# A change to a kernel

A Trainium2 kernel in Tile for eight cores. Each change is traced through the code before it is run; then its result is given, and at the end why.

## The inputs

From the reference program:

~~~python
D_MODEL = 1024
BATCH = 1
SEQ = 256
DEPTH = 2
DEC_BATCH = 1
DEC_SEQ = 1024
PAST_LEN = 128
N_MIXERS = 2
N_ATTN_LAYERS = (DEPTH + 1) // 2
N_CONV_LAYERS = DEPTH // 2
HEAD_DIM = 64
N_HEADS = D_MODEL // HEAD_DIM
N_KV_HEADS = 4
GROUP = N_HEADS // N_KV_HEADS
Q_DIM = N_HEADS * HEAD_DIM
KV_DIM = N_KV_HEADS * HEAD_DIM
QKV_DIM = Q_DIM + 2 * KV_DIM
Q_BLOCK = 128
GRID_W = 64
ROPE_AXIS_DIM = HEAD_DIM // 2
ROPE_THETA = 10000.0
CONV_WIDTH = 31
CONV_PAD = CONV_WIDTH // 2
FFN_DIM = ((8 * D_MODEL + 3 * 256 - 1) // (3 * 256)) * 256
RMS_EPS = 1e-6
LN_EPS = 1e-5
kernel_name = "hybrid_axial_gqa_conformer_encoder"
_first_inputs = setup_float32
_narrow_inputs = setup_float32
~~~

The reference program's inputs, by name, type and shape, before any split over the cores:

~~~text
x_prompt: bfloat16 [1, 256, 1024]
x_sample: bfloat16 [1, 1024, 1024]
attn_norm_g: bfloat16 [1, 1024]
w_qkv: bfloat16 [1, 1024, 1536]
q_norm_g: bfloat16 [1, 64]
k_norm_g: bfloat16 [1, 64]
w_o: bfloat16 [1, 1024, 1024]
conv_norm_g: bfloat16 [1, 1024]
conv_w_in: bfloat16 [1, 1024, 2048]
conv_b_in: bfloat16 [1, 2048]
dw_w: bfloat16 [1, 31, 1024]
dw_b: bfloat16 [1, 1024]
conv_ln_g: bfloat16 [1, 1024]
conv_ln_b: bfloat16 [1, 1024]
conv_w_out: bfloat16 [1, 1024, 1024]
conv_b_out: bfloat16 [1, 1024]
ffn_norm_g: bfloat16 [2, 1024]
w_gate: bfloat16 [2, 1024, 2816]
w_up: bfloat16 [2, 1024, 2816]
w_down: bfloat16 [2, 2816, 1024]
final_norm_g: bfloat16 [1024]
~~~

## The kernel

This version passes the check below. Lines that stand in the diff are not repeated here, as marked.

~~~python
from contextlib import ExitStack
import ml_dtypes
import numpy as np
import concourse.bass as bass
import concourse.tile as tile
from concourse import mybir
BF = mybir.dt.bfloat16
F32 = mybir.dt.float32
F16 = mybir.dt.float16
F32R = mybir.dt.float32r
A = mybir.AluOpType
AF = mybir.ActivationFunctionType
AX = mybir.AxisListType
ALL = ("core_a", "core_b", "hbm")
NS, NP, T = 128, 32, 160
FF = 2816
NF = FF // 128
WS = 160
WP = 64
W = WS + WP
RING = 20
def input_shard_spec():
    return {"x_prompt": (None, ALL, None), "x_sample": (None, ALL, None)}
def _rope_table():
    inv = (np.float32(10000.0) ** (-np.arange(0, 32, 2, dtype=np.float32) / np.float32(32))).astype(np.float32)
# ... lines 26 to 32 stand in the diff
            a = (row if d[p] < 32 else col) * inv[d[p] % 16]
            out[r, p, 0] = np.cos(a)
            out[r, p, 1] = np.sin(a)
    return out
def _consts():
    c = np.zeros((128, 5, 128), np.float32)
    c[:, 0, :] = np.eye(128)
    c[:, 1, :] = 1.0
    for b in range(2):
        c[64 * b : 64 * b + 64, 2, 64 * b : 64 * b + 64] = 1.0
    for m in range(128):
        if m % 32 < 16:
            c[m + 16, 3, m] = -1.0
        else:
            c[m - 16, 3, m] = 1.0
    for s in range(4):
        for k in range(8):
            if 4 * k + s < 31:
                c[4 * k + s, 4, s * 8 + k] = 1.0
        c[32 * s : 32 * s + 32, 4, 64:96] = np.eye(32)
    return c
def bc(ap, n, axis=1):
    v = ap.unsqueeze(axis)
    shp = list(v.shape)
    shp[axis] = n
    return v.broadcast_to(shp)
def kernel(tc, ins, outs):
    nc = tc.nc
    PE, DVE, ACT, POOL = nc.tensor, nc.vector, nc.scalar, nc.gpsimd
    wq_d = ins["w_qkv"][0]
    grp = [list(range(8))]
    rope_d = nc.inline_tensor(_rope_table().reshape(8, 128, 2 * T), name="rope_tab")
    const_d = nc.inline_tensor(_consts().reshape(128, 640).astype(ml_dtypes.bfloat16), name="const_tab")
    with ExitStack() as es:
        P = es.enter_context(tc.sbuf_pool(name="persist", bufs=1))
        WT = es.enter_context(tc.sbuf_pool(name="wts", bufs=1))
        PS = es.enter_context(tc.psum_pool(name="psum", bufs=8))
        at = ExitStack()
        AP_ = at.enter_context(tc.sbuf_pool(name="attn", bufs=1))
# ... lines 72 to 129 stand in the diff
                g.append(wblk(ins["w_gate"][li], 256 * i))
# ... lines 131 to 200 stand in the diff
        def qk_unit(wb, tabs, out3):
            cosg, sing, rot = tabs
            pv = bank()[:, 0 : 2 * T].rearrange("p (c t) -> p c t", t=T)
            for i in range(2):
                for k in range(8):
                    PE.matmul(pv[:, i, :], wb[:, k, 128 * i : 128 * i + 128], xn[:, k, :], start=(k == 0), stop=(k == 7))
            yield
            s2 = AW.tile([128, 2, T], F32R, name="s2", tag="s2")
            ACT.activation(s2[:], pv, AF.Square)
            mv = bank()[:, 0 : 2 * T].rearrange("p (c t) -> p c t", t=T)
            PE.matmul(mv, blkr[:], s2[:], start=True, stop=True)
# ... lines 212 to 361 stand in the diff
                for kk in range(2):
                    kv = 2 * hf + kk
                    for j in range(2):
                        PE.matmul(
                            Sp[64 * j : 64 * j + 64, 256 * kk : 256 * kk + 256],
                            QTp[64 * j : 64 * j + 64, 2 * kv : 2 * kv + 2, :],
                            (KTp if kv % 2 == j else KXp)[64 * j : 64 * j + 64, kv // 2, :, :],
                            start=True,
# ... lines 370 to 389 stand in the diff
            for kv in range(4):
                for b in range(2):
                    for j in range(2):
                        PE.matmul(
                            S[j][:, 256 * b + 64 * kv : 256 * b + 64 * kv + 64],
                            (KTp if kv % 2 == j else KXp)[64 * j : 64 * j + 64, kv // 2, 4 * b : 4 * b + 4, :],
                            QTp[64 * j : 64 * j + 64, 2 * kv : 2 * kv + 2, :],
# ... lines 397 to 409 stand in the diff
                    PE.matmul(
# ... lines 411 to 417 stand in the diff
            for kv in range(4):
                PE.transpose(tb[:].bitcast(BF)[0:64, 128 * kv : 128 * kv + 128], optok[:, kv, :], ident)
# ... lines 420 to 444 stand in the diff
        w4p = bank()
        for g in range(32):
            for s in range(4):
                PE.matmul(
                    w4p[32 * s : 32 * s + 32, 8 * g : 8 * g + 8],
                    dwr[0:31, 32 * g : 32 * g + 32],
                    sel[0:31, 8 * s : 8 * s + 8],
                    start=True,
                    stop=True,
                    tile_position=(0, 32 * s),
                )
        w4 = P.tile([128, 32, 8], BF, name="w4")
        DVE.tensor_copy(w4[:], w4p[:, 0:256].rearrange("p (g k) -> p g k", k=8))
        at.close()
        CP = es.enter_context(tc.sbuf_pool(name="conv", bufs=1, reuse_waits="tile"))
        FW = es.enter_context(tc.sbuf_pool(name="ffnw", bufs=2, reuse_waits="tile"))
        hT = CP.tile([128, NF, T], BF, name="hT")
        Wd = CP.tile([128, 32, 8, 32], BF, name="Wd", tag="Wd")
        U4 = CP.tile([128, 4, 8, W], BF, name="U4")
        ub_ = CP.tile([128, 8, W], BF, name="ubuf")
        EV = CP.tile([128, 2, 10, 4, 60], BF, name="EV")
        def proj_resid(nk, lhs, rhs, gname=None):
            for o0 in range(0, 8, 3):
                n = min(3, 8 - o0)
                pb = bank()
                for o in range(n):
                    for k in range(nk):
                        PE.matmul(pb[:, T * o : T * o + T], lhs(k, o0 + o), rhs(k), start=(k == 0), stop=(k == nk - 1))
                xv = x[:, o0 : o0 + n, :]
                DVE.tensor_tensor(xv, pb[:, 0 : T * n].rearrange("p (c t) -> p c t", t=T), xv, A.add)
                if gname is not None:
                    DVE.tensor_tensor(xg[:, o0 : o0 + n, :], xv, bc(V(gname, o0, n), T, 2), A.mult)
                ACT.activation(sq[:, o0 : o0 + n, :], xv, AF.Square)
        def norm_rstd(nm):
            ms = bank()
            for c in range(8):
                PE.matmul(ms[:, 0:T], ones, sq[:, c, :], start=(c == 0), stop=(c == 7))
            r = P.tile([128, T], F32, name=nm)
            rstd_from(ms[:, 0:T], r[:], eps6[:, 0:1])
            return r
        def ffn(wts, r, gnext):
            gb, ub, db = wts
            for f0 in range(0, NF, 3):
                n = min(3, NF - f0)
                S = [bank(), bank()]
                for gi, blks in ((0, gb), (1, ub)):
                    for f in range(n):
                        for k in range(8):
                            ff = f0 + f
                            PE.matmul(
                                S[gi][:, T * f : T * f + T],
                                blks[ff // 2][:, k, 128 * (ff % 2) : 128 * (ff % 2) + 128],
                                xg[:, k, :],
                                start=(k == 0),
                                stop=(k == 7),
                            )
                if f0 == 0:
                    r = r()
                gv = S[0][:, 0 : T * n].rearrange("p (c t) -> p c t", t=T)
                uv = S[1][:, 0 : T * n].rearrange("p (c t) -> p c t", t=T)
                tg = FW.tile([128, 3, T], F32, name="tg", tag="tg")
                sg = FW.tile([128, 3, T], BF, name="sg", tag="sg")
                tu = FW.tile([128, 3, T], BF, name="tu", tag="tu")
                DVE.tensor_tensor(tg[:, 0:n, :], gv, bc(r[:], n), A.mult)
                ACT.activation(sg[:, 0:n, :], tg[:, 0:n, :], AF.Silu)
                DVE.tensor_tensor(tu[:, 0:n, :], uv, bc(r[:], n), A.mult)
                DVE.tensor_tensor(hT[:, f0 : f0 + n, :], sg[:, 0:n, :], tu[:, 0:n, :], A.mult)
            proj_resid(
                NF,
                lambda k, o: db[o // 2][k // 8][:, k % 8, 128 * (o % 2) : 128 * (o % 2) + 128],
                lambda k: hT[:, k, :],
                gname=gnext,
            )
        proj_resid(8, lambda k, o: wo[o // 2][:, k, 128 * (o % 2) : 128 * (o % 2) + 128], lambda k: OT[:, k, :], gname="fg0")
        POOL.memset(U4[:], 0.0)
        POOL.memset(ub_[:], 0.0)
        POOL.memset(EV[:, :, 0, :, :], 0.0)
        POOL.memset(EV[:, :, 9, :, :], 0.0)
        for g in range(0, 32, 4):
            POOL.tensor_tensor(
                Wd[:, g : g + 4, :, :].rearrange("p g k c -> p (g k) c"),
                bc(rep32, 32, 1),
                w4[:, g : g + 4, :].rearrange("p g k -> p (g k)").unsqueeze(2).broadcast_to([128, 32, 32]),
                A.mult,
            )
        ffn(ffn_weights(0), lambda: norm_rstd("rstdf0"), "cg")
        ci = [wblk(ins["conv_w_in"][0], 256 * i) for i in (0, 4, 1, 5, 2, 6, 3, 7)]
        co = [wblk(ins["conv_w_out"][0], 256 * i) for i in range(4)]
        edge = CP.tile([128, 2, 4, 60], BF, name="edge")
        pid = DVE.partition_id()
        with tc.collective(replica_groups=grp, shared_outs=[EV[:]], sems=2) as cc:
            rcv = None
            for c in range(8):
                pb = bank()
                for gi in range(2):
                    wt = ci[2 * (c // 2) + gi]
                    for k in range(8):
                        PE.matmul(
                            pb[:, T * gi : T * gi + T],
                            wt[:, k, 128 * (c % 2) : 128 * (c % 2) + 128],
                            xg[:, k, :],
                            start=(k == 0),
                            stop=(k == 7),
                        )
                if c == 0:
                    rcv = norm_rstd("rstdc")
                tag = FW.tile([128, 2, T], F32, name="tag", tag="tag")
# ... lines 552 to 560 stand in the diff
                if c % 4 == 3:
                    hf = c // 4
                    hs = slice(4 * hf, 4 * hf + 4)
                    for e, o in enumerate((15, NS, WS + 15, WS + NP)):
                        POOL.tensor_copy(edge[:, hf, :, 15 * e : 15 * e + 15], ub_[:, hs, o : o + 15])
                    cc.remote_dma_broadcast_einops(
                        EV[:, hf, 1:9, :, :], edge[:, hf], remote_sem=cc.sems[hf], repeat="R p c t -> S p R c t"
                    )
            for hf in range(2):
                cc.wait_inc(cc.sems[hf], 16, acquire=[EV[:, hf]])
        for c in range(8):
            POOL.tensor_scalar(x[:, c, :], x[:, c, :], V("bo", c), None, A.add)
        for hf in range(2):
            hs = slice(4 * hf, 4 * hf + 4)
            left = EV[:, hf, bass.ds(pid, 1), :, :].rearrange("p r c t -> p (r c) t")
            right = EV[:, hf, bass.ds(pid + 2, 1), :, :].rearrange("p r c t -> p (r c) t")
            DVE.tensor_copy(ub_[:, hs, 0:15], left[:, :, 15:30])
            DVE.tensor_copy(ub_[:, hs, 15 + NS : 30 + NS], right[:, :, 0:15])
            DVE.tensor_copy(ub_[:, hs, WS : WS + 15], left[:, :, 45:60])
            DVE.tensor_copy(ub_[:, hs, WS + 15 + NP : WS + 30 + NP], right[:, :, 30:45])
            n_cp = 0
            for j in range(4):
                for s in range(4):
                    o_ = U4[32 * s : 32 * s + 32, j, hs, 0 : W - s]
                    i_ = ub_[32 * j : 32 * j + 32, hs, s:W]
                    if n_cp % 4 == 1:
                        ACT.copy(o_, i_)
                    elif n_cp % 5 == 3:
                        POOL.tensor_copy(o_, i_)
                    else:
                        DVE.tensor_copy(o_, i_)
                    n_cp += 1
        v = CP.tile([128, 8, T], BF, name="v")
        v2 = CP.tile([128, 8, T], BF, name="v2")
        st = bank()
# ... lines 596 to 602 stand in the diff
                            pb[32 * j : 32 * j + 32, lo : lo + n],
                            Wd[:, 4 * c + j, k, :],
                            U4[:, j, c, off + 4 * k : off + 4 * k + n],
                            start=(k == 0),
                            stop=(k == 7),
                            tile_position=(0, 32 * j),
                        )
            ACT.activation(v[:, c, :], pb[:, 0:T], AF.Identity, bias=V("dwb", c))
            DVE.tensor_tensor(v2[:, c, :], v[:, c, :], v[:, c, :], A.mult)
            if c > 0:
                PE.matmul(st[:, 0:T], ones, v[:, c - 1, :], start=(c == 1), stop=False)
                PE.matmul(st2[:, 0:T], ones, v2[:, c - 1, :], start=(c == 1), stop=False)
        PE.matmul(st[:, 0:T], ones, v[:, 7, :], start=False, stop=True)
        PE.matmul(st2[:, 0:T], ones, v2[:, 7, :], start=False, stop=True)
        mu = P.tile([128, T], F32, name="mu")
        var = P.tile([128, T], F32, name="var")
        DVE.tensor_scalar(mu[:], st[:, 0:T], 1.0 / 1024, None, A.mult)
        DVE.tensor_tensor(var[:], mu[:], mu[:], A.mult)
        DVE.scalar_tensor_tensor(var[:], st2[:, 0:T], 1.0 / 1024, var[:], A.mult, A.subtract)
        rstd_from(var[:], var[:], eps6[:, 1:2], scale=1.0)
        z = CP.tile([128, 8, T], BF, name="z")
        for c in range(0, 8, 2):
            d = FW.tile([128, 2, T], F32, name="d", tag="d")
            DVE.tensor_tensor(d[:], v[:, c : c + 2, :], bc(mu[:], 2), A.subtract)
            DVE.tensor_tensor(d[:], d[:], bc(var[:], 2), A.mult)
            for i in range(2):
                ACT.activation(z[:, c + i, :], d[:, i, :], AF.Silu, bias=V("lnb", c + i), scale=V("lng", c + i))
        proj_resid(8, lambda k, o: co[o // 2][:, k, 128 * (o % 2) : 128 * (o % 2) + 128], lambda k: z[:, k, :], gname="fg1")
        ffn(ffn_weights(1), lambda: norm_rstd("rstdf1"), None)
        rf = norm_rstd("rstdz")
        yT = CP.tile([128, 8, T], BF, name="yT")
        yo = CP.tile([128, 1280], BF, name="yo")
        EY = CP.tile([128, 8, 1280], BF, name="EY", tag="Wd")
        for c in range(8):
            DVE.scalar_tensor_tensor(yT[:, c, :], x[:, c, :], V("fin", c), rf[:], A.mult, A.mult)
        tp = bank()[:].bitcast(BF)[:, 0:256]
        for hf in range(2):
            tb = bank()[:].bitcast(BF)[:, 0:512]
            for c in range(4):
                cc_ = 4 * hf + c
                PE.transpose(tb[:, 128 * c : 128 * c + 128], yT[:, cc_, 0:NS], ident)
            DVE.tensor_copy(yo[:, 512 * hf : 512 * hf + 512], tb)
        for cc_ in range(8):
            q = cc_ // 2
            PE.transpose(
                tp[32 * q : 32 * q + 32, 128 * (cc_ % 2) : 128 * (cc_ % 2) + 128],
                yT[:, cc_, NS:T],
                ident,
                tile_position=(0, 32 * q),
            )
        ACT.copy(yo[:, 1024:1280], tp)
        with tc.collective(replica_groups=grp, shared_outs=[EY[:]], sems=1) as cc:
            (s1,) = cc.sems
            cc.remote_dma_broadcast_einops(EY[:], yo[:], remote_sem=s1, repeat="R p f -> S p R f")
# ... lines 657 to 666 stand in the diff
                in_=EY[32 * q : 32 * q + 32, :, 1024:1280],
            )
~~~

## The check

Each version is built for the chip and then run in the instruction-level simulator with its race detector on. The run must end, and the outputs must be finite and agree with the reference within bounds. A version can fail by a data race, a semaphore race, a deadlock, NaN or inf, wrong values, a read of memory that it has not written, or a refusal by the build. The simulator fills memory that was never written with NaN and refuses most reads of bytes that still belong to an earlier tile. Tile gives a tile its slot at its first write; tiles of one tag take their slots in the order in which the code first writes them, while other ready work may be reordered; a deadlock over slots is found when the kernel is built.

## Change 1, to the kernel above

~~~diff
--- before.py
+++ after.py
@@ -26,7 +26,8 @@
     out = np.zeros((8, 128, 2, T), np.float32)
     d = np.arange(128) % 64
     for r in range(8):
-        tok = np.concatenate([128 * r + np.arange(NS), 32 * r + np.arange(NP)])
+        loc = np.concatenate([np.arange(15, 113), np.arange(15), np.arange(113, 128)])
+        tok = np.concatenate([128 * r + loc, 32 * r + np.arange(NP)])
         row = (tok // 64).astype(np.float32)
         col = (tok % 64).astype(np.float32)
         for p in range(128):
@@ -72,58 +73,71 @@
         AW = at.enter_context(tc.sbuf_pool(name="attnw", bufs=2))
         def bank():
             return PS.tile([128, 512], F32, name="bk", tag="bk", bufs=8)
-        def wblk(src, c0, k0=0, nk=8):
+        def wblk(src, c0, k0=0, nk=8, gate=None):
             t = WT.tile([128, 8, 256], BF, name="wb", tag="wb", bufs=RING)
-            nc.sync.dma_start(
-                out=t[:, 0:nk, :], in_=src[128 * k0 : 128 * (k0 + nk), c0 : c0 + 256].rearrange("(k p) c -> p k c", p=128)
-            )
+            if gate is not None:
+                DVE.tensor_copy(t[0:1, 0, 0:1], gate)
+            for a, b in ((0, nk // 2), (nk // 2, nk)):
+                nc.sync.dma_start(
+                    out=t[:, a:b, :],
+                    in_=src[128 * (k0 + a) : 128 * (k0 + b), c0 : c0 + 256].rearrange("(k p) c -> p k c", p=128),
+                )
             return t
+        warm = AP_.tile([128, 512], BF, name="warm")
+        DVE.memset(warm[:], 0.0)
+        ACT.preload_act_table_set("natural_log_exp_and_others")
+        wb_ = bank()
+        for _ in range(10):
+            PE.matmul(wb_[:], warm[:, 0:128], warm[:], start=True, stop=True)
         xs = AP_.tile([128, 1024], BF, name="xs")
         xp = AP_.tile([32, 1024], BF, name="xp")
         cst = P.tile([128, 640], BF, name="cst")
         vrA = AP_.tile([16, 128], BF, name="vrA")
         vrB = AP_.tile([96, 128], BF, name="vrB")
-        nc.sync.dma_start(out=xs[:], in_=ins["x_sample"][0])
-        nc.scalar.dma_start(out=xp[:], in_=ins["x_prompt"][0])
-        nc.scalar.dma_start(out=cst[:], in_=const_d[:, :])
         DVE.memset(vrA[:], 0.0)
         DVE.memset(vrB[:], 0.0)
-        nc.scalar.dma_start(out=vrA[0:8, :], in_=ins["attn_norm_g"][0].rearrange("(n c) -> n c", c=128))
+        nc.sync.dma_start(out=xs[0:98, :], in_=ins["x_sample"][0, 15:113, :])
+        nc.scalar.dma_start(out=cst[:], in_=const_d[:, :])
+        nc.sync.dma_start(out=xs[98:113, :], in_=ins["x_sample"][0, 0:15, :])
+        nc.scalar.dma_start(out=xp[:], in_=ins["x_prompt"][0])
+        nc.sync.dma_start(out=xs[113:128, :], in_=ins["x_sample"][0, 113:128, :])
+        nc.sync.dma_start(out=vrA[0:8, :], in_=ins["attn_norm_g"][0].rearrange("(n c) -> n c", c=128))
         for i, nm in enumerate(("q_norm_g", "k_norm_g")):
-            for h in range(2):
-                nc.scalar.dma_start(out=vrA[8 + i : 9 + i, 64 * h : 64 * h + 64], in_=ins[nm][0:1, :])
+            nc.scalar.dma_start(
+                out=vrA[8 + i : 9 + i, :].rearrange("p (h c) -> p h c", h=2), in_=bc(ins[nm][0:1, :], 2)
+            )
+        wk_ = wblk(wq_d, 1024)
+        wv_ = wblk(wq_d, 1280)
+        wq = [wblk(wq_d, 256 * i) for i in range(4)]
         pid_p = nc.gpsimd.partition_id()
         rope = AP_.tile([128, 2, T], F32, name="rope")
         POOL.dma_start(out=rope[:], in_=rope_d[bass.ds(pid_p, 1), :, :].rearrange("r p (a t) -> (r p) a t", a=2))
         VR = {"ag": 0, "q_norm_g": 8, "k_norm_g": 9}
-        r0 = 0
-        for nm, ap in (
-            ("fg0", ins["ffn_norm_g"][0]),
-            ("fg1", ins["ffn_norm_g"][1]),
-            ("cg", ins["conv_norm_g"][0]),
-            ("bin", ins["conv_b_in"][0]),
-            ("dwb", ins["dw_b"][0]),
-            ("lng", ins["conv_ln_g"][0]),
-            ("lnb", ins["conv_ln_b"][0]),
-            ("bo", ins["conv_b_out"][0]),
-            ("fin", ins["final_norm_g"]),
-        ):
-            n = ap.shape[0] // 128
-            POOL.dma_start(out=vrB[r0 : r0 + n, :], in_=ap.rearrange("(n c) -> n c", c=128))
-            VR[nm] = 16 + r0
-            r0 += n
         dwr = AP_.tile([32, 1024], BF, name="dwr")
-        POOL.dma_start(out=dwr[0:31, :], in_=ins["dw_w"][0])
+        def late_loads():
+            r0 = 0
+            for nm, ap in (
+                ("fg0", ins["ffn_norm_g"][0]),
+                ("fg1", ins["ffn_norm_g"][1]),
+                ("cg", ins["conv_norm_g"][0]),
+                ("bin", ins["conv_b_in"][0]),
+                ("dwb", ins["dw_b"][0]),
+                ("lng", ins["conv_ln_g"][0]),
+                ("lnb", ins["conv_ln_b"][0]),
+                ("bo", ins["conv_b_out"][0]),
+                ("fin", ins["final_norm_g"]),
+            ):
+                n = ap.shape[0] // 128
+                POOL.dma_start(out=vrB[r0 : r0 + n, :], in_=ap.rearrange("(n c) -> n c", c=128))
+                VR[nm] = 16 + r0
+                r0 += n
+            POOL.dma_start(out=dwr[0:31, :], in_=ins["dw_w"][0])
         ident = cst[:, 0:128]
         ones = cst[:, 128:256]
         blk1 = cst[:, 256:384]
         rotT = cst[:, 384:512]
         sel = cst[:, 512:544]
         rep32 = cst[:, 576:608]
-        wk_ = wblk(wq_d, 1024)
-        wv_ = wblk(wq_d, 1280)
-        wq = [wblk(wq_d, 256 * i) for i in range(4)]
-        wo = [wblk(ins["w_o"][0], 256 * i) for i in range(4)]
         def ffn_weights(li):
             g, u = [], []
             for i in range(11):
@@ -131,70 +145,69 @@
                 u.append(wblk(ins["w_up"][li], 256 * i))
             d = [[wblk(ins["w_down"][li], 256 * i, k0, min(8, NF - k0)) for k0 in (0, 8, 16)] for i in range(4)]
             return g, u, d
-        ACT.preload_act_table_set("natural_log_exp_and_others")
         eps6 = P.tile([128, 2], F32, name="eps6")
         DVE.memset(eps6[:, 0:1], 1e-6)
         DVE.memset(eps6[:, 1:2], 1e-5)
-        onesf = AP_.tile([128, 128], F32, name="onesf")
-        DVE.memset(onesf[:], 1.0)
         rs = AP_.tile([128, 2], F32, name="rs")
         DVE.memset(rs[:], 1.0)
         VA = AP_.tile([128, 8, 4, 65], BF, name="VA")
         VAp = AP_.tile([128, 2, 4, 65], BF, name="VAp")
-        NM = AP_.tile([128, 8, 65], BF, name="NM")
-        NMp = AP_.tile([128, 4, 65], BF, name="NMp")
-        DVE.memset(VA[:, :, :, 64:65], 1.0)
-        DVE.memset(VAp[:, :, :, 64:65], 1.0)
-        DVE.memset(NM[:], 0.0)
-        DVE.memset(NMp[:], 0.0)
+        vl = AP_.tile([128, 2, 4, 65], BF, name="vl")
+        DVE.memset(vl[:, :, :, 64:65], 1.0)
         x = P.tile([128, 8, T], F32, name="x")
         xg = P.tile([128, 8, T], BF, name="xg")
         sq = P.tile([128, 8, T], BF, name="sq")
         xn = AP_.tile([128, 8, T], F16, name="xn")
         junk = AP_.tile([128, 1024], BF, name="junk")
+        xsn = AP_.tile([128, 1024], F16, name="xsn")
+        xpn = AP_.tile([32, 1024], F16, name="xpn")
+        id16 = AP_.tile([128, 128], F16, name="id16")
+        DVE.tensor_copy(id16[:], ident)
+        vec = P.tile([128, 112], F32, name="vec")
+        vt = bank()
         ACT.activation(junk[:], xs[:], AF.Square, accum_out=rs[:, 0:1])
-        ACT.activation(junk[0:32, :], xp[:], AF.Square, accum_out=rs[0:32, 1:2])
+        DVE.scalar_tensor_tensor(xpn[:], xp[:], 1.0, xp[:], A.mult, A.mult, accum_out=rs[0:32, 1:2])
         ACT.activation(rs[:], rs[:], AF.Ln, bias=eps6[:, 0:1], scale=1.0 / 1024)
         ACT.activation(rs[:], rs[:], AF.Exp, scale=-0.5)
-        vec = P.tile([128, 112], F32, name="vec")
-        vt = bank()
+        for hf in range(2):
+            hs = slice(512 * hf, 512 * hf + 512)
+            DVE.tensor_scalar(xsn[:, hs], xs[:, hs], rs[:, 0:1], None, A.mult)
+        DVE.tensor_scalar(xpn[:], xp[:], rs[0:32, 1:2], None, A.mult)
+        def V(nm, i=0, n=1):
+            return vec[:, VR[nm] + i : VR[nm] + i + n]
         PE.transpose(vt[:].bitcast(BF)[:, 0:16], vrA[:], cst[0:16, 0:16])
         DVE.tensor_copy(vec[:, 0:16], vt[:].bitcast(BF)[:, 0:16])
-        def V(nm, i=0, n=1):
-            return vec[:, VR[nm] + i : VR[nm] + i + n]
-        tvs = []
         for hf in range(2):
-            tb = bank()
-            tv = tb[:].bitcast(BF)[:, 0 : 4 * T].rearrange("p (c t) -> p c t", t=T)
+            tv = bank()[:].bitcast(F16)[:, 0 : 4 * T].rearrange("p (c t) -> p c t", t=T)
             for c in range(4):
                 cc = 4 * hf + c
-                PE.transpose(tv[:, c, 0:NS], xs[:, 128 * cc : 128 * cc + 128], ident)
-                PE.transpose(tv[:, c, NS:T], xp[:, 128 * cc : 128 * cc + 128], cst[0:32, 0:32])
-            tvs.append(tv)
-        dg = AP_.tile([128, 2, 128], F32, name="dg")
-        DVE.tensor_scalar(dg[:, 0, :], ident, rs[:, 0:1], None, A.mult)
-        DVE.tensor_scalar(dg[0:32, 1, 0:32], cst[0:32, 0:32], rs[0:32, 1:2], None, A.mult)
-        rb = bank()
-        PE.matmul(rb[:, 0:NS], onesf[:], dg[:, 0, :], start=True, stop=True)
-        PE.matmul(rb[:, NS:T], onesf[0:32, :], dg[0:32, 1, 0:32], start=True, stop=True)
-        rbc = AP_.tile([128, T], F32, name="rbc")
-        DVE.tensor_copy(rbc[:], rb[:, 0:T])
-        for c in range(8):
-            DVE.scalar_tensor_tensor(xn[:, c, :], tvs[c // 4][:, c % 4, :], V("ag", c), rbc[:], A.mult, A.mult)
-        for hf in range(2):
-            ACT.copy(x[:, 4 * hf : 4 * hf + 4, :], tvs[hf])
+                PE.transpose(tv[:, c, 0:NS], xsn[:, 128 * cc : 128 * cc + 128], id16[:])
+                PE.transpose(tv[:, c, NS:T], xpn[:, 128 * cc : 128 * cc + 128], id16[0:32, 0:32])
+            for c in range(4):
+                if c % 2:
+                    ACT.activation(xn[:, 4 * hf + c, :], tv[:, c, :], AF.Copy, scale=V("ag", 4 * hf + c))
+                else:
+                    DVE.tensor_scalar(xn[:, 4 * hf + c, :], tv[:, c, :], V("ag", 4 * hf + c), None, A.mult)
         cosq = AP_.tile([128, T], F32, name="cosq")
         sinq = AP_.tile([128, T], F32, name="sinq")
         cosk = AP_.tile([128, T], F32, name="cosk")
-        rq = AP_.tile([128, 128], BF, name="rq")
-        rk = AP_.tile([128, 128], BF, name="rk")
+        rq = AP_.tile([128, 128], F32R, name="rq")
+        rk = AP_.tile([128, 128], F32R, name="rk")
         blkr = AP_.tile([128, 128], F32R, name="blkr")
         POOL.tensor_copy(blkr[:], blk1)
+        POOL.tensor_scalar(rk[:], rotT, V("k_norm_g"), None, A.mult)
         POOL.tensor_scalar(cosk[:], rope[:, 0, :], V("k_norm_g"), None, A.mult)
-        POOL.tensor_scalar(rk[:], rotT, V("k_norm_g"), None, A.mult)
+        POOL.tensor_scalar(rq[:], rotT, V("q_norm_g"), None, A.mult)
         POOL.tensor_scalar(cosq[:], rope[:, 0, :], V("q_norm_g"), 0.125, A.mult, A.mult)
         POOL.tensor_scalar(sinq[:], rope[:, 1, :], 0.125, None, A.mult)
-        POOL.tensor_scalar(rq[:], rotT, V("q_norm_g"), None, A.mult)
+        def x_resid():
+            for hf in range(2):
+                tv = bank()[:].bitcast(BF)[:, 0 : 4 * T].rearrange("p (c t) -> p c t", t=T)
+                for c in range(4):
+                    cc = 4 * hf + c
+                    PE.transpose(tv[:, c, 0:NS], xs[:, 128 * cc : 128 * cc + 128], ident)
+                    PE.transpose(tv[:, c, NS:T], xp[:, 128 * cc : 128 * cc + 128], cst[0:32, 0:32])
+                ACT.copy(x[:, 4 * hf : 4 * hf + 4, :], tv)
         def rstd_from(ms, out, eps_ap, scale=1.0 / 1024):
             ACT.activation(out, ms, AF.Ln, bias=eps_ap, scale=scale)
             ACT.activation(out, out, AF.Exp, scale=-0.5)
@@ -212,150 +225,145 @@
             tt = AW.tile([128, 2, T], F32, name="tt", tag="tt")
             ACT.activation(tt[:], mv, AF.Ln, bias=eps6[:, 0:1], scale=1.0 / 64)
             ACT.activation(tt[:], tt[:], AF.Exp, scale=-0.5)
-            qn = AW.tile([128, 2, T], F16, name="qn", tag="qn")
-            DVE.tensor_tensor(qn[:], pv, tt[:], A.mult)
-            qf = AW.tile([128, 2, T], F32, name="qf", tag="qf")
+            qf = AW.tile([128, 2, T], F32R, name="qf", tag="qf")
             DVE.tensor_tensor(qf[:], pv, tt[:], A.mult)
             yield
             rv = bank()[:, 0 : 2 * T].rearrange("p (c t) -> p c t", t=T)
-            PE.matmul(rv, rot[:], qn[:], start=True, stop=True)
+            PE.matmul(rv, rot[:], qf[:], start=True, stop=True)
             t1 = AW.tile([128, 2, T], F32, name="t1", tag="t1")
             POOL.tensor_tensor(t1[:], qf[:], bc(cosg[:], 2), A.mult)
             t2 = AW.tile([128, 2, T], F32, name="t2", tag="t2")
             DVE.tensor_tensor(t2[:], rv, bc(sing, 2), A.mult)
             DVE.tensor_tensor(out3, t1[:], t2[:], A.add)
         kloc = AP_.tile([128, 2, T], F16, name="kloc")
-        vloc = AP_.tile([128, 2, T], BF, name="vloc")
         KT = AP_.tile([128, 8, 2, T], F16, name="KT")
         KX = AP_.tile([128, 8, 2, T], F16, name="KX")
-        VT = AP_.tile([128, 8, 2, T], BF, name="VT")
+        VP = AP_.tile([32, 8, 4, 65], BF, name="VP")
         QT = AP_.tile([128, 8, T], F16, name="QT")
-        with tc.collective(replica_groups=grp, shared_outs=[KT[:], VT[:]], sems=2) as cc:
-            k_sem, v_sem = cc.sems
+        with tc.collective(replica_groups=grp, shared_outs=[KT[:], VA[:], VP[:]], sems=3) as cc:
+            k_sem, v_sem, p_sem = cc.sems
             ku = qk_unit(wk_, (cosk, rope[:, 1, :], rk), kloc[:])
             next(ku)
-            pv = bank()[:, 0 : 2 * T].rearrange("p (c t) -> p c t", t=T)
-            for i in range(2):
-                for k in range(8):
-                    PE.matmul(pv[:, i, :], wv_[:, k, 128 * i : 128 * i + 128], xn[:, k, :], start=(k == 0), stop=(k == 7))
+            pv = bank()
+            for k in range(8):
+                PE.matmul(pv[:, 0:256], xn[:, k, 0:NS], wv_[:, k, :], start=(k == 0), stop=(k == 7))
+            next(ku)
+            pv2 = bank()
+            for k in range(8):
+                PE.matmul(pv2[0:32, 0:256], xn[:, k, NS:T], wv_[:, k, :], start=(k == 0), stop=(k == 7))
             for _ in ku:
                 pass
             cc.remote_dma_broadcast_einops(KT[:], kloc[:], remote_sem=k_sem, repeat="R p c t -> S p R c t")
-            DVE.tensor_copy(vloc[:], pv)
-            cc.remote_dma_broadcast_einops(VT[:], vloc[:], remote_sem=v_sem, repeat="R p c t -> S p R c t")
+            ACT.copy(vl[:, 0, :, 0:64], pv[:, 0:256].rearrange("p (k d) -> p k d", d=64))
+            ACT.copy(vl[0:32, 1, :, 0:64], pv2[0:32, 0:256].rearrange("p (k d) -> p k d", d=64))
+            cc.remote_dma_broadcast_einops(VA[:], vl[:, 0], remote_sem=v_sem, repeat="R p c t -> S p R c t")
+            cc.remote_dma_broadcast_einops(VP[:], vl[0:32, 1], remote_sem=p_sem, repeat="R p c t -> S p R c t")
+            wo = [wblk(ins["w_o"][0], 256 * i, gate=kloc[0:1, 0, 0:1] if i == 0 else None) for i in range(4)]
+            late_loads()
             qu = [qk_unit(wq[u], (cosq, sinq[:], rq), QT[:, 2 * u : 2 * u + 2, :]) for u in range(4)]
             for st in range(3 + 2):
                 for u in range(4):
                     if 0 <= st - u // 2 < 3:
                         next(qu[u], None)
+            x_resid()
             cc.wait_inc(k_sem, 16, acquire=[KT[:]])
-            cc.wait_inc(v_sem, 16, acquire=[VT[:]])
-        for pr in range(2):
-            for j in range(2):
-                DVE.tensor_copy(KX[64 * j : 64 * j + 64, :, pr, :], KT[64 - 64 * j : 128 - 64 * j, :, pr, :])
+            cc.wait_inc(v_sem, 16, acquire=[VA[:]])
+            cc.wait_inc(p_sem, 16, acquire=[VP[:]])
+        def kx(eng, pr, j):
+            eng(KX[64 * j : 64 * j + 64, :, pr, :], KT[64 - 64 * j : 128 - 64 * j, :, pr, :])
+        kx(DVE.tensor_copy, 0, 1)
+        kx(ACT.copy, 0, 0)
+        kx(POOL.tensor_copy, 1, 1)
+        kx(ACT.copy, 1, 0)
         KTp = AP_.tile([128, 2, 8, NP], F16, name="KTp")
         KXp = AP_.tile([128, 2, 8, NP], F16, name="KXp")
-        VTp = AP_.tile([128, 2, 8, NP], BF, name="VTp")
         QTp = AP_.tile([128, 8, NP], F16, name="QTp")
-        for dst, src in ((KTp, KT), (KXp, KX), (VTp, VT)):
-            POOL.tensor_copy(dst[:], src[:, :, :, NS:T].rearrange("p r c t -> p c r t"))
-        POOL.tensor_copy(QTp[:], QT[:, :, NS:T])
+        def prompt_copies():
+            POOL.tensor_copy(QTp[:], QT[:, :, NS:T])
+            for dst, src in ((KTp, KT), (KXp, KX)):
+                POOL.tensor_copy(dst[:], src[:, :, :, NS:T].rearrange("p r c t -> p c r t"))
+            for R in range(8):
+                POOL.tensor_copy(VAp[32 * (R % 4) : 32 * (R % 4) + 32, R // 4, :, :], VP[:, R, :, :])
         def Ks(kv, j):
             return KT if kv % 2 == j else KX
-        NMh = AP_.tile([128, 8, 2, 2], F32, name="NMh")
-        NMR = AP_.tile([128, 8, 128], BF, name="NMR")
-        NMRp = AP_.tile([128, 4, 128], BF, name="NMRp")
         OT = P.tile([128, 8, T], BF, name="OT")
-        otok = AP_.tile([128, 16, 64], BF, name="otok")
-        optok = AP_.tile([128, 4, 64], BF, name="optok")
-        def v_tiles():
-            for R in range(8):
-                tb = bank()[:].bitcast(BF)[:, 0:256]
-                for pr in range(2):
-                    PE.transpose(tb[:, 128 * pr : 128 * pr + 128], VT[:, R, pr, 0:NS], ident)
-                ACT.copy(VA[:, R, :, 0:64], tb.rearrange("p (k d) -> p k d", d=64))
-            for b in range(2):
-                tb = bank()[:].bitcast(BF)[:, 0:256]
-                for pr in range(2):
-                    PE.transpose(tb[:, 128 * pr : 128 * pr + 128], VTp[:, pr, 4 * b : 4 * b + 4, :], ident)
-                ACT.copy(VAp[:, b, :, 0:64], tb.rearrange("p (k d) -> p k d", d=64))
-        def pass1(kv):
-            for i in range(2):
-                c = 2 * kv + i
-                for half in range(2):
-                    S = [bank(), bank()]
-                    for j in range(2):
-                        PE.matmul(
-                            S[j][:],
-                            QT[64 * j : 64 * j + 64, c, 0:NS],
-                            Ks(kv, j)[64 * j : 64 * j + 64, 4 * half : 4 * half + 4, kv // 2, 0:NS],
-                            start=True,
-                            stop=True,
-                        )
-                    for j in range(2):
-                        DVE.tensor_reduce(NMh[:, c, j, half : half + 1], S[j][:], AX.X, A.max, negate=True)
-                    yield
-        def rows(kv):
-            nv = NM[:, 2 * kv : 2 * kv + 2, :]
-            for j in range(2):
-                DVE.tensor_tensor(
-                    nv[:, :, 64 * j : 64 * j + 1],
-                    NMh[:, 2 * kv : 2 * kv + 2, j, 0:1],
-                    NMh[:, 2 * kv : 2 * kv + 2, j, 1:2],
-                    A.min,
-                )
-            nb = bank()
-            for i in range(2):
-                PE.matmul(nb[0:65, 128 * i : 128 * i + 128], NM[:, 2 * kv + i, :], ident, start=True, stop=True)
-            ACT.copy(NMR[0:65, 2 * kv : 2 * kv + 2, :], nb[0:65, 0:256].rearrange("p (h q) -> p h q", q=128))
-        PTs = {}
-        def pass2(kv):
-            PTs[kv] = []
-            for kp in range(4):
+        Ds, PTs = {}, {}
+        def pass1(c):
+            kv = c // 2
+            nmh = AW.tile([128, 2, 2], F32, name="nmh", tag="nmh", bufs=4)
+            for half in range(2):
                 S = [bank(), bank()]
                 for j in range(2):
                     PE.matmul(
                         S[j][:],
-                        ones[64 * j : 64 * j + 1, :],
-                        bc(NMR[64 * j : 64 * j + 1, 2 * kv : 2 * kv + 2, :], 2),
+                        QT[64 * j : 64 * j + 64, c, 0:NS],
+                        Ks(kv, j)[64 * j : 64 * j + 64, 4 * half : 4 * half + 4, kv // 2, 0:NS],
                         start=True,
-                        stop=False,
+                        stop=True,
                     )
-                for b in range(2):
+                for j in range(2):
+                    DVE.tensor_reduce(nmh[:, half, j : j + 1], S[j][:], AX.X, A.max, negate=True)
+                yield
+            D = AW.tile([128, 2, 128], BF, name="D", tag="D", bufs=4)
+            nm = AW.tile([128, 2], F32, name="nm", tag="nm", bufs=4)
+            DVE.tensor_tensor(nm[:], nmh[:, 0, :], nmh[:, 1, :], A.min)
+            POOL.tensor_tensor(D[:], bc(ident, 2), nm[:].unsqueeze(2).broadcast_to([128, 2, 128]), A.mult)
+            Ds[c] = D
+        def pass2(c):
+            kv = c // 2
+            D = Ds[c]
+            PT = AW.tile([128, 2, 8, 128], BF, name="PT", tag="PT", bufs=3)
+            PTs[c] = PT
+            for half in range(2):
+                S = [bank(), bank()]
+                for a in range(2):
+                    for j in range(2):
+                        h = j ^ a
+                        PE.matmul(
+                            S[j][:].rearrange("p (b q) -> p b q", q=128)[:, :, 64 * h : 64 * h + 64],
+                            ones[64 * h : 64 * h + 64, :],
+                            bc(D[64 * h : 64 * h + 64, j, 64 * h : 64 * h + 64], 4),
+                            start=True,
+                            stop=False,
+                        )
+                for b in range(4):
                     for j in range(2):
                         PE.matmul(
-                            S[j][:, 256 * b : 256 * b + 256],
-                            Ks(kv, j)[64 * j : 64 * j + 64, 2 * kp + b, kv // 2, 0:NS],
-                            QT[64 * j : 64 * j + 64, 2 * kv : 2 * kv + 2, 0:NS],
+                            S[j][:, 128 * b : 128 * b + 128],
+                            Ks(kv, j)[64 * j : 64 * j + 64, 4 * half + b, kv // 2, 0:NS],
+                            QT[64 * j : 64 * j + 64, c, 0:NS],
                             start=False,
-                            stop=(b == 1),
+                            stop=(b == 3),
                         )
-                PT = AW.tile([128, 2, 2, 2, 128], BF, name="PT", tag="PT", bufs=8)
                 for j in range(2):
-                    ACT.activation(PT[:, j].rearrange("p b h q -> p (b h q)"), S[j][:], AF.Exp)
-                PTs[kv].append(PT)
+                    ACT.activation(
+                        PT[:, j, 4 * half : 4 * half + 4, :].rearrange("p b q -> p (b q)"), S[j][:], AF.Exp
+                    )
                 yield
-        def av(kv):
+        def av(c):
+            kv = c // 2
             ob = bank()
             for j in range(2):
-                for i in range(2):
-                    hh = 2 * i + j
-                    for kb in range(8):
-                        PE.matmul(
-                            ob[:, 65 * hh : 65 * hh + 65],
-                            PTs[kv][kb // 2][:, j, kb % 2, i, :],
-                            VA[:, kb, kv, :],
-                            start=(kb == 0),
-                            stop=(kb == 7),
-                        )
-            obv = ob[:, 0:260].rearrange("p (h d) -> p h d", d=65)
-            rc = AW.tile([128, 4, 1], F32, name="rc", tag="rc")
+                for kb in range(8):
+                    PE.matmul(
+                        ob[:, 65 * j : 65 * j + 65],
+                        PTs[c][:, j, kb, :],
+                        VA[:, kb, kv, :],
+                        start=(kb == 0),
+                        stop=(kb == 7),
+                    )
+            obv = ob[:, 0:130].rearrange("p (h d) -> p h d", d=65)
+            rc = AW.tile([128, 2, 1], F32, name="rc", tag="rc")
             DVE.reciprocal(rc[:], obv[:, :, 64:65])
-            DVE.tensor_tensor(otok[:, 4 * kv : 4 * kv + 4, :], obv[:, :, 0:64], rc[:].broadcast_to([128, 4, 64]), A.mult)
-            tb = bank()[:].bitcast(BF)[:, 0:256]
-            for i in range(2):
-                PE.transpose(tb[:, 128 * i : 128 * i + 128], otok[:, 4 * kv + 2 * i : 4 * kv + 2 * i + 2, :], ident)
-            ACT.copy(OT[:, 2 * kv : 2 * kv + 2, 0:NS], tb.rearrange("p (c t) -> p c t", t=128))
+            otok = AW.tile([128, 2, 64], BF, name="otok", tag="otok")
+            for j in range(2):
+                ACT.activation(otok[:, j, :], obv[:, j, 0:64], AF.Copy, scale=rc[:, j, :])
+            yield
+            tb = bank()[:].bitcast(BF)[:, 0:128]
+            PE.transpose(tb, otok[:], ident)
+            ACT.copy(OT[:, c, 0:NS], tb)
+        NMp = AP_.tile([128, 4], F32, name="NMp")
+        Dp = AP_.tile([128, 4, 128], BF, name="Dp")
         def prompt1():
             for hf in range(2):
                 Sp = bank()
@@ -370,20 +378,18 @@
                             stop=True,
                         )
                 DVE.tensor_reduce(
-                    NMp[:, 2 * hf : 2 * hf + 2, 0:1], Sp[:].rearrange("p (k t) -> p k t", t=256), AX.X, A.max, negate=True
+                    NMp[:, 2 * hf : 2 * hf + 2], Sp[:].rearrange("p (k t) -> p k t", t=256), AX.X, A.max, negate=True
                 )
-            DVE.tensor_copy(NMp[:, :, 64:65], NMp[:, :, 0:1])
-            nb = bank()
-            for kv in range(4):
-                PE.matmul(nb[0:65, 128 * kv : 128 * kv + 128], NMp[:, kv, :], ident, start=True, stop=True)
-            ACT.copy(NMRp[0:65, :, :], nb[0:65, :].rearrange("p (h q) -> p h q", q=128))
+            POOL.tensor_tensor(Dp[:], bc(ident, 4), NMp[:].unsqueeze(2).broadcast_to([128, 4, 128]), A.mult)
+        PTp = AP_.tile([128, 2, 4, 2, 64], BF, name="PTp")
+        optok = AP_.tile([128, 4, 64], BF, name="optok")
         def prompt2():
             S = [bank(), bank()]
             for j in range(2):
                 PE.matmul(
                     S[j][:],
-                    ones[64 * j : 64 * j + 1, :],
-                    bc(NMRp[64 * j : 64 * j + 1, :, 64 * j : 64 * j + 64], 2),
+                    ones[64 * j : 64 * j + 64, :],
+                    bc(Dp[64 * j : 64 * j + 64, :, 64 * j : 64 * j + 64], 2),
                     start=True,
                     stop=False,
                 )
@@ -397,13 +403,13 @@
                             start=False,
                             stop=(kv == 3 and b == 1),
                         )
-            PTp = AW.tile([128, 2, 4, 2, 64], BF, name="PTp", tag="PTp", bufs=1)
             for j in range(2):
                 ACT.activation(
                     PTp[:, :, :, j, :].rearrange("p b k q -> p (b k) q"),
                     S[j][:].rearrange("p (m q) -> p m q", q=64),
                     AF.Exp,
                 )
+        def prompt_av():
             ob = bank()
             for kv in range(4):
                 for b in range(2):
@@ -411,7 +417,7 @@
                         ob[:, 65 * kv : 65 * kv + 65], PTp[:, b, kv, :, :], VAp[:, b, kv, :], start=(b == 0), stop=(b == 1)
                     )
             obv = ob[:, 0:260].rearrange("p (h d) -> p h d", d=65)
-            rc = AW.tile([128, 4, 1], F32, name="rc", tag="rc")
+            rc = AP_.tile([128, 4, 1], F32, name="rcp")
             DVE.reciprocal(rc[:], obv[:, :, 64:65])
             DVE.tensor_tensor(optok[:], obv[:, :, 0:64], rc[:].broadcast_to([128, 4, 64]), A.mult)
             tb = bank()
@@ -420,25 +426,34 @@
             tv = tb[:].bitcast(BF)[0:64, 0:512].rearrange("p (k j h q) -> p k j h q", k=4, j=2, h=2)
             OTv = OT[:].rearrange("p (k h) t -> p k h t", h=2)
             for j in range(2):
-                ACT.copy(OTv[64 * j : 64 * j + 64, :, :, NS:T], tv[:, :, j, :, :])
-        for _ in pass1(0):
-            pass
-        rows(0)
-        v_tiles()
-        for kv in range(4):
-            g1 = pass1(kv + 1) if kv < 3 else iter(())
-            g2 = pass2(kv)
-            for _ in range(4):
-                next(g2, None)
-                next(g1, None)
-            if kv == 3:
+                (ACT.copy if j else DVE.tensor_copy)(OTv[64 * j : 64 * j + 64, :, :, NS:T], tv[:, :, j, :, :])
+        for c in range(2):
+            for _ in pass1(c):
+                pass
+        avs = {}
+        for c in range(8):
+            g1 = pass1(c + 2) if c < 6 else iter(())
+            g2 = pass2(c)
+            next(g1, None)
+            next(g2, None)
+            if c == 2:
+                prompt_copies()
+            if c > 1:
+                next(avs[c - 2], None)
+            next(g1, None)
+            next(g2, None)
+            next(g1, None)
+            if c == 6:
                 prompt1()
-            if kv < 3:
-                rows(kv + 1)
-            if kv > 0:
-                av(kv - 1)
+            if c > 0:
+                avs[c - 1] = av(c - 1)
+                next(avs[c - 1])
         prompt2()
-        av(3)
+        next(avs[6], None)
+        avs[7] = av(7)
+        next(avs[7])
+        prompt_av()
+        next(avs[7], None)
         vtb = bank()
         PE.transpose(vtb[:].bitcast(BF)[:, 0:96], vrB[:], cst[0:96, 0:96])
         DVE.tensor_copy(vec[:, 16:112], vtb[:].bitcast(BF)[:, 0:96])
@@ -552,9 +567,10 @@
                 DVE.tensor_tensor(tag[:], pb[:, 0 : 2 * T].rearrange("p (c t) -> p c t", t=T), bc(rcv[:], 2), A.mult)
                 th = FW.tile([128, T], F32, name="th", tag="th")
                 ACT.activation(th[:], tag[:, 1, :], AF.Sigmoid, bias=V("bin", 8 + c))
-                DVE.scalar_tensor_tensor(
-                    ub_[:, c, 15 : 15 + NS], tag[:, 0, 0:NS], V("bin", c), th[:, 0:NS], A.add, A.mult
-                )
+                for lo, n, w0 in ((0, 98, 30), (98, 15, 15), (113, 15, 128)):
+                    DVE.scalar_tensor_tensor(
+                        ub_[:, c, w0 : w0 + n], tag[:, 0, lo : lo + n], V("bin", c), th[:, lo : lo + n], A.add, A.mult
+                    )
                 DVE.scalar_tensor_tensor(
                     ub_[:, c, WS + 15 : WS + 15 + NP], tag[:, 0, NS:T], V("bin", c), th[:, NS:T], A.add, A.mult
                 )
@@ -596,7 +612,7 @@
         st2 = bank()
         for c in range(8):
             pb = bank()
-            for lo, n, off in ((0, NS, 0), (NS, NP, WS)):
+            for lo, n, off in ((0, 98, 15), (98, 15, 0), (113, 15, 113), (NS, NP, WS)):
                 for k in range(8):
                     for j in range(4):
                         PE.matmul(
@@ -657,10 +673,11 @@
             cc.wait_inc(s1, 16, acquire=[EY[:]])
         for q in range(4):
             eng = nc.sync if q % 2 == 0 else nc.scalar
-            eng.dma_start(
-                out=outs[1][0, 256 * q : 256 * q + 256, :].rearrange("(r p) f -> p r f", p=128),
-                in_=EY[:, 2 * q : 2 * q + 2, 0:1024],
-            )
+            for p0, n, t0 in ((0, 98, 15), (98, 15, 0), (113, 15, 113)):
+                eng.dma_start(
+                    out=outs[1][0, 256 * q : 256 * q + 256, :].rearrange("(r p) f -> p r f", p=128)[t0 : t0 + n],
+                    in_=EY[p0 : p0 + n, 2 * q : 2 * q + 2, 0:1024],
+                )
         for q in range(4):
             nc.scalar.dma_start(
                 out=outs[0][0][:, 256 * q : 256 * q + 256].rearrange("(r p) f -> p r f", p=32),
~~~

### Trace

1. Inventory, in diff order.
 - `_rope_table`: sample tokens permuted to 15..112, 0..14, 113..127.
 - `wblk`: two half DMAs per block and an optional DVE `gate` write; tag "wb", 20 slots.
 - Start-up: `warm` matmuls, split loads of `xs`, `late_loads`, `id16`, `xsn`, `xpn`, and fp16 transposes into `xn`.
 - `rq`, `rk`, `qf` become F32R; `qn` goes. V is computed token-major into `vl`, then sent to `VA` and `VP`; three semaphores.
 - Attention runs per chunk c, with diagonal tiles `D` in place of `NMR`; prompt attention is split.
 - Convolution: `ub_` writes, tap matmuls and output DMAs follow the permuted order.

2. Permutation. `ub_` holds token t at column 15+t. The writes `(0, 98, 30), (98, 15, 15), (113, 15, 128)` put token 15 at 30, token 0 at 15 and token 113 at 128. The taps use offsets 15, 0 and 113, the tokens' own numbers. The largest sample tap read ends at 113+28+15 = 156, under W. The output writes `EY` rows 0..97 to t0=15, 98..112 to 0, and 113..127 to 113. Loads and rope use the same order, and key order cancels because K and V share it. Each tap group closes for one `lo` before the next starts in that quadrant.

3. Weights. The last `w_down` block has nk=6, cut 0:3 and 3:6. For `wo[0]` the slot is the seventh of 20, so no release is needed. DVE writes one element from `kloc`, and the DMA after it overwrites that element under a tracked dependency. `kloc` does not depend on `wo`, so the sync queue cannot form a cycle there.

4. First reads. `vrB` and `dwr` are filled in `late_loads`, before the printed `vtb` transpose; `VR` names such as "fg0" exist by then. Is `vl` fully written? Its column 64 is set by `DVE.memset(vl[:, :, :, 64:65], 1.0)`; columns 0:64 of `vl[:, 0]` and `vl[0:32, 1]` come from the two `ACT.copy` lines, so every broadcast byte has a writer. `VAp` gets R=0..7 at partition 32*(R%4), block R//4, which is the key order of `KTp[..., 4b:4b+4, :]`.

5. Start-up operands. `tv` spans 4*160 fp16 = 1280 bytes, inside one bank; `id16` matches `xsn` and `xpn`. `rs[0:32, 1:2]` comes from a DVE `accum_out` with an F32 destination. The Trainium skill does not state the semantics of that form for `scalar_tensor_tensor`; a small risk remains. `xn` as fp16 against bf16 weights was already mixed in the other operand order. F32R operands for the rotation are both F32R, written as such by POOL and DVE.

6. Semaphores. Each of `k_sem`, `v_sem`, `p_sem` has one broadcast and one wait for 16, with its own acquired tile. The waits stand before the `kx` copies and before any read of `VA` or `VP`.

7. Generators. `pass1` needs three `next` calls: two yields, then the `D` write. The loop gives three; c=0,1 are run whole beforehand. `pass2(c)` gets two, covering halves 0 and 1. At c=2, `avs[0]` gets its second half before `avs[1]` opens; after the loop `avs[6]` then `avs[7]` close. With "otok" at 2 and "PT" at 3 slots, at most two `PT` tiles are live, since `av(c-1)` follows `pass2(c)`. In code order at most two `D` tiles are live, of four. `prompt_copies` at c=2 precedes `prompt1` at c=6.

8. Banks. A `pass1` step holds two, a `pass2` step two, `av` one. All readers follow in code before eight further banks are first written, except short spans; `tb` of `av` is taken only at its second step. `wb_` has no reader and frees after its matmuls. No cycle of slots appears.

9. The seed matmuls in `pass2`: two writes with `start=True` go into one bank. For S[0]: a=0 gives h=0, columns 128b..128b+63; a=1 gives h=1, columns 128b+64..128b+127, again `start=True`. The Trainium skill's PSUM page says such a matmul clears written bits over the whole 2 KiB bank in its quadrants. Hence the h=0 columns lose their bits. The next QK matmul, `start=False` over columns 128b..128b+127, adds on h=1 columns but overwrites on h=0 columns. For S[1] the order is h=1 then h=0, so queries 64..127 lose the seed. The maximum is certainly not subtracted for half of the queries of each head.

10. Does that loss reach the output? For a given query and head, the loss is the same for all b and both halves, so every key has shift 0. `av` divides by the sum of the same exponentials through the ones column of `VA`, so the shift cancels. What remains is overflow. Query and key are RMS-normalised over 64 dimensions, each of length about 8 times its gain, and the 0.125 factor bounds a score by 8 times the gains. With gains near 1, exp(8) is about 2981, harmless in bf16 and fp32. Inf needs a score above 88, a gain product near 11; the gain values are not printed. No NaN is forced.

11. Row tiles. The seed for S[0] uses rows 0..63, then 64..127. The skill forbids different row tiles accessing one bank at once. The order is (S0,h0), (S1,h1), (S0,h1), (S1,h0), each 256 columns. The third needs the row group of the second, and matmuls complete in program order, so the first has ended when the second has. The first QK into S0 uses rows 0..63 and follows the fourth on that group, after the third. The second QK, into S1 with rows 64..127, could start while the fourth is still ending on rows 0..63 in S1; between them only the first QK stands, in the same row group as the fourth, so program-order completion does not by itself part them. The first QK starts after the fourth leaves group 0, and starts are in order too, so the second QK starts no earlier. That closes it.

12. Prompt seeds. `prompt2` seeds each S[j] by one 512-column matmul (2*4*64), so only one start occurs and all bits are set. `Dp` rows 64j..64j+63 hold that head's diagonal, and the sum over them yields the right column.

13. Remaining sequence. `av` maps c to kv=c//2 and head 2c+j; the transposed `otok` puts j at partitions 64j, matching `OT`. `vec[:, 16:112]` is still written after attention, before "fg0" is used. `PT` needs 3*4096 bytes against 8*2048 before, offsetting part of `VP`, `xsn` and `xpn`.

14. Weighing. The single certain defect is the cleared seed of step 9, but it cancels in the softmax unless the gains are large. The next risks are inf from large gains, an objection to the overlapping open groups, and the accumulator form of step 5. The riskiest new access is the second `start=True` into S[j]; what makes it harmless is normalisation by `DVE.reciprocal(rc[:], obv[:, :, 64:65])`. The forecast is a pass, with moderate doubt.

Verdict before the run: it passes the check (chance of passing: 66 in 100).

### Result

The version failed with a data race.

~~~text
concourse.bass_interp.WorkerRaceCondition: Worker process crashed during simulation: 1 (exit code 1), 2 (exit code 1), 3 (exit code 1), 4 (exit code 1), 5 (exit code 1), 6 (exit code 1), 7 (exit code 1), 8 (exit code 1)
Worker 1 raised bass_rust.PsumBankConflict: PSUM bank conflict (core 0): PE WRITE(bk_524) and the earlier PE WRITE(bk_524) both use PSUM bank 4, partitions 0-31, and nothing orders them: the earlier instruction is PE instruction #310 and engine PE is only synchronized with PE instructions through #298. PSUM collision: two Tensor Engine matmuls from different row tiles (stationary operands at SBUF partitions 0 and 64, tiling mode 64x128) write the same PSUM bank quadrant (partitions 0-127 and 0-127) without ordering. The PE array runs different row tiles of one tiling mode concurrently; on trn2 [cut]
Prior Instruction I-526 :  PE Matmult wait:S[Pool_88]>=24 out=[dt.float32@bk_524_set:[[512, 128], [128, 4], [1, 64]]] in=[dt.bfloat16@D_495_set:[[256, 64], [0, 4], [1, 64]], dt.bfloat16@cst_125_set+128:[[640, 64], [1, 128]]] start_tensor_calc=True stop_tensor_calc=False tile_size=(64, 128) tile_position=(0, 0) ldweights=False  layer=timed_kernel
Current Instruction I-528 :  PE Matmult out=[dt.float32@bk_524_set+64:[[512, 128], [128, 4], [1, 64]]] in=[dt.bfloat16@D_495_set+16448:[[256, 64], [0, 4], [1, 64]], dt.bfloat16@cst_125_set+41088:[[640, 64], [1, 128]]] start_tensor_calc=True stop_tensor_calc=False tile_size=(64, 128) tile_position=(64, 0) ldweights=False  layer=timed_kernel
Prior Instruction Traceback:
File "kernel.py", line 438, in kernel
next(g2, None)
File "kernel.py", line 322, in pass2
PE.matmul(
~~~

## Trying a fix

Both writes come from the seed in `pass2`. I-526 (PE #310) reads `D_495` from partition 0 and fills columns 0:64 of each block of `bk_524`, which is `S[0]`, at tile_position (0, 0). I-528 reads `D` at offset 16448 = 64*256+64, partition 64, j=0, and fills the columns from 64 at (64, 0). The change's `h = j ^ a` thus puts two row tiles into each bank; queue order is not enough, and PE is synchronized only through #298. Step 11 wrongly accepted this. In `S[1]`, the seed on rows 0..63 and the QK on rows 64..127 repeat the slip. Each seed needs one tile spanning all rows, which also removes step 9's second `start=True`. `D` is already diagonal over 128 partitions. `prompt2` keeps one row half per bank. The message's tail is cut.

~~~diff
--- before.py
+++ after.py
@@ -317,14 +317,12 @@
             for half in range(2):
                 S = [bank(), bank()]
-                for a in range(2):
-                    for j in range(2):
-                        h = j ^ a
-                        PE.matmul(
-                            S[j][:].rearrange("p (b q) -> p b q", q=128)[:, :, 64 * h : 64 * h + 64],
-                            ones[64 * h : 64 * h + 64, :],
-                            bc(D[64 * h : 64 * h + 64, j, 64 * h : 64 * h + 64], 4),
-                            start=True,
-                            stop=False,
-                        )
+                for j in range(2):
+                    PE.matmul(
+                        S[j][:],
+                        ones,
+                        bc(D[:, j, :], 4),
+                        start=True,
+                        stop=False,
+                    )
                 for b in range(4):
                     for j in range(2):
~~~

Each seed now spans all 128 rows, writes 4*128 = 512 columns in one bank and starts it once; the QK matmuls into `S[j]` then use only row half j. Off-diagonal zeros leave the sum exact. No slot or space is added. The new risk is a full-row tile followed by a 64-row tile in one bank; the message names only row tiles of one mode. Code after the first `pass2`, unreached so far, may hide a second fault. Chance of passing: 80 in 100.

The patched version passed the check.

The pass confirms that one full-row seed per `S[j]`, followed by QK on rows 64j, clears the check; it was not run on a chip. This cures the fault at every printed `pass2` pair. "Each seed needs one tile spanning all rows" is too strict: both 64-query halves of head j's diagonal laid on rows 64j to 64j+63, and seeded from those rows by one matmul, would also part no bank between two row halves. No other printed place needs mending.

## Why change 1 failed

The deciding rule stands in the Trainium skill's PSUM page: different row tiles may not write one bank × quadrant at the same time, and software has to part them. Disjoint columns do not help.

A full-row seed leaves only one partial row tile, rows 64j, in each bank. Before the change the lines were protected by `ones[64 * j : 64 * j + 1, :]`, whose row tile started where the QK matmuls of `S[j]` start.

A chip is exposed too: the page measures error 1004 at four or more fp32 columns, here 256. This exact spacing is not run.

The trace in hindsight. Step 11 found the right pair and closed it wrongly: "The third needs the row group of the second, and matmuls complete in program order, so the first has ended when the second has." It assumed that the third cannot start until the second has ended. The TensorE page says otherwise: the drain of one matmul overlaps the fill of the next, and matmuls on different row groups start about 4 ns apart. In-order completion is therefore no synchronisation between row tiles. The same kind of argument wrongly closed the later pairs of a seed and a QK matmul, and step 11 did not examine the seed pair of `S[1]`, the second and the fourth.

Step 9's second fault is sound by the PSUM page's rule: the second `start=True` clears the bits of the first seed's columns. The patched version lacks it, having one full-bank seed. Step 10's cancellation was never tested, since the failing run stopped at the collision. Step 14 left the collision out of its risks, because step 11 had dismissed it, and so forecast a pass. It also wrongly called the cleared seed the single certain defect and the second `start=True` write harmless through normalisation: that write is itself the one that collides, and no division repairs a collision.

To carry over. When a change makes matmuls of one tiling mode at different stationary start partitions write one quadrant of a PSUM bank, require a real wait or an explicit drain between them, or one row tile per bank and quadrant; in-order matmul completion and disjoint columns do not order them. One seed spanning all rows also removes the clash, as it is not a row tile of the same tiling mode.
